# Reordering the first row pair of the seven-product output projection, with the block combinations for k = 6 and 7 re-timed to match

A Trainium2 kernel in Tile, reviewed for correctness before it was run.

## The reference

~~~python
import math
import jax, jax.numpy as jnp
from jax import lax
import numpy as np
D_MODEL = 2048
BATCH = 1
SEQ = 512
DEPTH = 1
CHUNK = 64
MEM_TOKENS = 256
NORM_EPS = 1e-6
GDN_HEAD_DIM = 128
GDN_WIDTH = D_MODEL // 2
GDN_HEADS = GDN_WIDTH // GDN_HEAD_DIM
GDN_CONV = 4
GDN_COLS = 4 * GDN_WIDTH + 2 * GDN_HEADS
RWKV_HEAD_DIM = 64
RWKV_WIDTH = D_MODEL - GDN_WIDTH
RWKV_HEADS = RWKV_WIDTH // RWKV_HEAD_DIM
RWKV_DECAY_RANK = 64
RWKV_AAA_RANK = 64
RWKV_GATE_RANK = 160
RWKV_GN_EPS = 64e-5
RWKV_COLS = 3 * RWKV_WIDTH + RWKV_DECAY_RANK + RWKV_AAA_RANK + RWKV_GATE_RANK
IN_PROJ_COLS = GDN_COLS + RWKV_COLS
XA_HEADS = 4
XA_HEAD_DIM = D_MODEL // XA_HEADS
D_FF = 4 * D_MODEL
kernel_name = "hybrid_gdn_rwkv7_xattn_block"
def _rmsnorm(x, gain, eps=NORM_EPS):
    xf = x.astype(jnp.float32)
    y = xf * lax.rsqrt(jnp.mean(xf * xf, axis=-1, keepdims=True) + eps)
    return (y * gain.astype(jnp.float32)).astype(x.dtype)
def _l2norm(x, eps=1e-6):
    return x * lax.rsqrt(jnp.sum(x * x, axis=-1, keepdims=True) + eps)
def _causal_depthwise_conv(x, w):
    K, C = w.shape
    return lax.conv_general_dilated(
        x, w[:, None, :].astype(x.dtype), window_strides=(1,),
        padding=((K - 1, 0),), dimension_numbers=("NWC", "WIO", "NWC"),
        feature_group_count=C)
def _token_shift(y):
    return jnp.pad(y, ((0, 0), (1, 0), (0, 0)))[:, :-1]
def _gated_delta_chunked(q, k, v, g, beta):
    B, T, H, Dk = q.shape
    Dv = v.shape[-1]
    NC = T // CHUNK
    def chunks4(t):
        return t.reshape(B, NC, CHUNK, H, t.shape[-1]).transpose(0, 3, 1, 2, 4)
    def chunks3(t):
        return t.reshape(B, NC, CHUNK, H).transpose(0, 3, 1, 2)
    qc, kc, vc = chunks4(q), chunks4(k), chunks4(v)
    bc = chunks3(beta)
    G = jnp.cumsum(chunks3(g), axis=-1)
    idx = jnp.arange(CHUNK)
    causal = idx[:, None] >= idx[None, :]
    strict = idx[:, None] > idx[None, :]
    diff = G[..., :, None] - G[..., None, :]
    gamma = jnp.where(causal, jnp.exp(jnp.where(causal, diff, 0.0)), 0.0)
    kb = kc * bc[..., None]
    vb = vc * bc[..., None]
    M = jnp.where(strict, jnp.einsum("bhnid,bhnjd->bhnij", kb, kc) * gamma, 0.0)
    eye = jnp.eye(CHUNK, dtype=q.dtype)
    rhs = jnp.concatenate([vb, kb * jnp.exp(G)[..., None]], axis=-1)
    sol = lax.linalg.triangular_solve(M + eye, rhs, left_side=True, lower=True,
                                      unit_diagonal=True)
    U, W = sol[..., :Dv], sol[..., Dv:]
    Aqk = jnp.einsum("bhnid,bhnjd->bhnij", qc, kc) * gamma
    q_dec = qc * jnp.exp(G)[..., None]
    G_last = G[..., -1]
    k_tail = kc * jnp.exp(G_last[..., None] - G)[..., None]
    def step(S, xs):
        U_c, W_c, qd, kt, A_c, gl = xs
        v_new = U_c - jnp.einsum("bhik,bhkv->bhiv", W_c, S)
        o = jnp.einsum("bhik,bhkv->bhiv", qd, S) + jnp.einsum("bhij,bhjv->bhiv", A_c, v_new)
        S = S * jnp.exp(gl)[..., None, None] + jnp.einsum("bhik,bhiv->bhkv", kt, v_new)
        return S, o
    xs = tuple(jnp.moveaxis(t, 2, 0) for t in (U, W, q_dec, k_tail, Aqk, G_last))
    S0 = jnp.zeros((B, H, Dk, Dv), q.dtype)
    _, o = lax.scan(step, S0, xs)
    return o.transpose(1, 0, 3, 2, 4).reshape(B, T, H, Dv)
def _gdn_group(y_g, conv_w, A_log, dt_bias, norm_w):
    B, T, _ = y_g.shape
    H, Dh, GW = GDN_HEADS, GDN_HEAD_DIM, GDN_WIDTH
    qkv = jax.nn.silu(_causal_depthwise_conv(y_g[..., :3 * GW], conv_w)).astype(jnp.float32)
    q, k, v = [t.reshape(B, T, H, Dh) for t in jnp.split(qkv, 3, axis=-1)]
    q = _l2norm(q) * (Dh ** -0.5)
    k = _l2norm(k)
    yf = y_g.astype(jnp.float32)
    z = yf[..., 3 * GW:4 * GW].reshape(B, T, H, Dh)
    a_dt = yf[..., 4 * GW:4 * GW + H]
    b = yf[..., 4 * GW + H:4 * GW + 2 * H]
    g = -jnp.exp(A_log.astype(jnp.float32)) * jax.nn.softplus(a_dt + dt_bias.astype(jnp.float32))
    beta = jax.nn.sigmoid(b)
    o = _gated_delta_chunked(q, k, v, g, beta)
    o = o * lax.rsqrt(jnp.mean(o * o, axis=-1, keepdims=True) + NORM_EPS)
    o = o * norm_w.astype(jnp.float32) * jax.nn.silu(z)
    return o.reshape(B, T, GW)
def _rwkv7_scan(r, w, k, v, a_vec, b_vec):
    B, T, H, N = r.shape
    def step(S, xs):
        r_t, w_t, k_t, v_t, a_t, b_t = xs
        Sa = jnp.einsum("bhvk,bhk->bhv", S, a_t)
        S = S * w_t[:, :, None, :] + Sa[..., :, None] * b_t[..., None, :] \
            + v_t[..., :, None] * k_t[..., None, :]
        return S, jnp.einsum("bhvk,bhk->bhv", S, r_t)
    xs = tuple(jnp.moveaxis(t, 1, 0) for t in (r, w, k, v, a_vec, b_vec))
    S0 = jnp.zeros((B, H, N, N), r.dtype)
    _, o = lax.scan(step, S0, xs)
    return jnp.moveaxis(o, 0, 1)
def _rwkv_group(y_r, mu, w0, w2, a0, a2, g2, k_k, k_a, r_k, ln_w, ln_b):
    B, T, _ = y_r.shape
    H, N, W = RWKV_HEADS, RWKV_HEAD_DIM, RWKV_WIDTH
    y = y_r.astype(jnp.float32)
    y = y + (_token_shift(y) - y) * mu.astype(jnp.float32)
    r, k, v = y[..., :W], y[..., W:2 * W], y[..., 2 * W:3 * W]
    o0 = 3 * W
    w_lo = y[..., o0:o0 + RWKV_DECAY_RANK]
    a_lo = y[..., o0 + RWKV_DECAY_RANK:o0 + RWKV_DECAY_RANK + RWKV_AAA_RANK]
    g_lo = y[..., o0 + RWKV_DECAY_RANK + RWKV_AAA_RANK:]
    w_log = -jax.nn.softplus(-(w0 + jnp.tanh(w_lo) @ w2)) - 0.5
    decay = jnp.exp(-jnp.exp(w_log))
    a = jax.nn.sigmoid(a0 + a_lo @ a2)
    g = jax.nn.sigmoid(g_lo) @ g2
    def heads(t):
        return t.reshape(B, T, H, N)
    kk = _l2norm(heads(k * k_k))
    k = k * (1.0 + (a - 1.0) * k_a)
    r_h, k_h, v_h, a_h = heads(r), heads(k), heads(v), heads(a)
    o = _rwkv7_scan(r_h, heads(decay), k_h, v_h, -kk, kk * a_h)
    mean = jnp.mean(o, axis=-1, keepdims=True)
    var = jnp.mean(jnp.square(o - mean), axis=-1, keepdims=True)
    o = ((o - mean) * lax.rsqrt(var + RWKV_GN_EPS)).reshape(B, T, W) * ln_w + ln_b
    bonus = jnp.sum(r_h * k_h * r_k, axis=-1, keepdims=True) * v_h
    return (o + bonus.reshape(B, T, W)) * g
def _cross_attention(hn, mn, wq, wk, wv, wo):
    B, T, D = hn.shape
    M = mn.shape[1]
    q = (hn @ wq).reshape(B, T, XA_HEADS, XA_HEAD_DIM)
    k = (mn @ wk).reshape(B, M, XA_HEADS, XA_HEAD_DIM)
    v = (mn @ wv).reshape(B, M, XA_HEADS, XA_HEAD_DIM)
    s = jnp.einsum("bthd,bmhd->bhtm", q, k).astype(jnp.float32) * (XA_HEAD_DIM ** -0.5)
    p = jax.nn.softmax(s, axis=-1).astype(hn.dtype)
    o = jnp.einsum("bhtm,bmhd->bthd", p, v).reshape(B, T, D)
    return o @ wo
def setup_inputs(seed: int = 0) -> dict:
    key = jax.random.key(seed)
    keys = jax.random.split(key, 32)
    counter = [0]
    def nk():
        counter[0] += 1
        return keys[counter[0] - 1]
    f32 = jnp.float32
    L, D = DEPTH, D_MODEL
    def nrm(shape, scale):
        return jax.random.normal(nk(), shape, f32) * scale
    def gain(shape):
        return 1.0 + nrm(shape, 0.02)
    x = nrm((BATCH, SEQ, D), 1.0)
    mem = nrm((BATCH, MEM_TOKENS, D), 1.0)
    norm_mix = gain((L, D))
    w_in = nrm((L, D, IN_PROJ_COLS), D ** -0.5)
    gdn_conv_w = nrm((L, GDN_CONV, 3 * GDN_WIDTH), GDN_CONV ** -0.5)
    gdn_A_log = jnp.log(jax.random.uniform(nk(), (L, GDN_HEADS), f32, 1.0, 16.0))
    dt = jnp.exp(jax.random.uniform(nk(), (L, GDN_HEADS), f32, math.log(1e-3), math.log(1e-1)))
    gdn_dt_bias = dt + jnp.log(-jnp.expm1(-dt))
    gdn_norm_w = gain((L, GDN_HEAD_DIM))
    rwkv_mu = jax.random.uniform(nk(), (L, RWKV_COLS), f32, 0.0, 1.0)
    rwkv_w0 = jax.random.uniform(nk(), (L, RWKV_WIDTH), f32, -6.0, -0.5)
    rwkv_w2 = nrm((L, RWKV_DECAY_RANK, RWKV_WIDTH), 0.2 * RWKV_DECAY_RANK ** -0.5)
    rwkv_a0 = nrm((L, RWKV_WIDTH), 0.1)
    rwkv_a2 = nrm((L, RWKV_AAA_RANK, RWKV_WIDTH), 0.5 * RWKV_AAA_RANK ** -0.5)
    rwkv_g2 = nrm((L, RWKV_GATE_RANK, RWKV_WIDTH), RWKV_GATE_RANK ** -0.5)
    rwkv_k_k = 0.85 + nrm((L, RWKV_WIDTH), 0.02)
    rwkv_k_a = gain((L, RWKV_WIDTH))
    rwkv_r_k = nrm((L, RWKV_HEADS, RWKV_HEAD_DIM), 0.1)
    rwkv_ln_w = gain((L, RWKV_WIDTH))
    rwkv_ln_b = nrm((L, RWKV_WIDTH), 0.01)
    w_out = nrm((L, D, D), D ** -0.5)
    norm_xattn = gain((L, D))
    norm_mem = gain((L, D))
    xattn_wq = nrm((L, D, D), D ** -0.5)
    xattn_wk = nrm((L, D, D), D ** -0.5)
    xattn_wv = nrm((L, D, D), D ** -0.5)
    xattn_wo = nrm((L, D, D), D ** -0.5)
    norm_mlp = gain((L, D))
    mlp_w_up = nrm((L, D, D_FF), D ** -0.5)
    mlp_w_down = nrm((L, D_FF, D), D_FF ** -0.5)
    norm_final = gain((D,))
    return {"x": x, "mem": mem, "norm_mix": norm_mix, "w_in": w_in,
            "gdn_conv_w": gdn_conv_w, "gdn_A_log": gdn_A_log, "gdn_dt_bias": gdn_dt_bias,
            "gdn_norm_w": gdn_norm_w, "rwkv_mu": rwkv_mu, "rwkv_w0": rwkv_w0,
            "rwkv_w2": rwkv_w2, "rwkv_a0": rwkv_a0, "rwkv_a2": rwkv_a2, "rwkv_g2": rwkv_g2,
            "rwkv_k_k": rwkv_k_k, "rwkv_k_a": rwkv_k_a, "rwkv_r_k": rwkv_r_k,
            "rwkv_ln_w": rwkv_ln_w, "rwkv_ln_b": rwkv_ln_b, "w_out": w_out,
            "norm_xattn": norm_xattn, "norm_mem": norm_mem, "xattn_wq": xattn_wq,
            "xattn_wk": xattn_wk, "xattn_wv": xattn_wv, "xattn_wo": xattn_wo,
            "norm_mlp": norm_mlp, "mlp_w_up": mlp_w_up, "mlp_w_down": mlp_w_down,
            "norm_final": norm_final}
def reference(x, mem, norm_mix, w_in, gdn_conv_w, gdn_A_log, gdn_dt_bias, gdn_norm_w,
              rwkv_mu, rwkv_w0, rwkv_w2, rwkv_a0, rwkv_a2, rwkv_g2, rwkv_k_k, rwkv_k_a,
              rwkv_r_k, rwkv_ln_w, rwkv_ln_b, w_out, norm_xattn, norm_mem, xattn_wq,
              xattn_wk, xattn_wv, xattn_wo, norm_mlp, mlp_w_up, mlp_w_down, norm_final):
    h = x
    for l in range(DEPTH):
        xn = _rmsnorm(h, norm_mix[l])
        y = xn @ w_in[l]
        o_gdn = _gdn_group(y[..., :GDN_COLS], gdn_conv_w[l], gdn_A_log[l],
                           gdn_dt_bias[l], gdn_norm_w[l])
        o_rwkv = _rwkv_group(y[..., GDN_COLS:], rwkv_mu[l], rwkv_w0[l], rwkv_w2[l],
                             rwkv_a0[l], rwkv_a2[l], rwkv_g2[l], rwkv_k_k[l], rwkv_k_a[l],
                             rwkv_r_k[l], rwkv_ln_w[l], rwkv_ln_b[l])
        mixed = jnp.concatenate([o_gdn, o_rwkv], axis=-1).astype(h.dtype)
        h = h + mixed @ w_out[l]
        h = h + _cross_attention(_rmsnorm(h, norm_xattn[l]), _rmsnorm(mem, norm_mem[l]),
                                 xattn_wq[l], xattn_wk[l], xattn_wv[l], xattn_wo[l])
        hn = _rmsnorm(h, norm_mlp[l])
        h = h + jnp.square(jax.nn.relu(hn @ mlp_w_up[l])) @ mlp_w_down[l]
    return _rmsnorm(h, norm_final)
_drawn_inputs = setup_inputs
def setup_inputs(seed=0):
    import zlib
    import numpy as np
    out = dict(_drawn_inputs(seed))
    spreads = {}
    factors = {'norm_mix': 2.906,
     'gdn_norm_w': 7.101,
     'rwkv_w2': 8.0,
     'rwkv_a0': 3.599,
     'rwkv_k_k': 39.607,
     'rwkv_k_a': 7.234,
     'rwkv_ln_w': 27.889,
     'rwkv_ln_b': 57.516,
     'norm_xattn': 8.0,
     'norm_mem': 8.0,
     'norm_mlp': 14.128,
     'norm_final': 8.135}
    for name, (base, spread) in spreads.items():
        noise = np.random.default_rng([zlib.crc32(name.encode()), seed]).standard_normal(out[name].shape)
        drawn = base * np.exp(spread * noise) if base else spread * noise
        out[name] = __import__('jax').numpy.asarray(drawn.astype(out[name].dtype))
    for name, factor in factors.items():
        out[name] = (out[name] * factor).astype(out[name].dtype)
    return out
~~~

## The kernel before

This version passed the check below.

Parts that the change does not touch are left out, as marked.

~~~python
import math
from contextlib import ExitStack
import numpy as np
import concourse.bass as bass
import concourse.tile as tile
from concourse import mybir
F32 = mybir.dt.float32
F32R = mybir.dt.float32r
AF = mybir.ActivationFunctionType
ALU = mybir.AluOpType
AX = mybir.AxisListType
PSUM = bass.MemoryType.PSUM
DRAM = bass.MemoryType.DRAM
P = 128
T = 512
M = 256
KD = 16
GH = 8
NIN = 59
C = math.exp(-0.5)
CST = {}
_off = 0
# ... lines 23 to 27 left out
NCST = _off
PRM = {}
# ... lines 30 to 36 left out
NPRM = _off
def constants():
    c = np.zeros((P, NCST), np.float32)
    def put(name, a):
        o, w = CST[name]
        c[:, o:o + w] = a
# ... lines 43 to 48 left out
    put("mA", np.tile(np.concatenate([st, inc], 1), (2, 1)))
# ... lines 50 to 53 left out
    put("lv64", np.concatenate([np.tile(level(64, 16 << l), (2, 1)) for l in range(2)], 1))
    put("cen", np.tile(np.eye(64) - 1.0 / 64, (2, 1)))
    put("sneg", -(i[:, None] < i[None, :]).astype(np.float32))
    put("mbias", np.where(i[:, None] <= i[None, :], 1e30, -1e30))
    put("rst64", np.tile((np.arange(512) % 64 != 0).astype(np.float32), (P, 1)))
    return c
def build(tc, I, out):
    nc = tc.nc
    V, S, GP, PE = nc.vector, nc.scalar, nc.gpsimd, nc.tensor
    es = ExitStack()
    pc = es.enter_context(tc.tile_pool(name="pc", bufs=1))
    pd = es.enter_context(tc.tile_pool(name="pd", bufs=1, space=DRAM))
    ps = es.enter_context(tc.tile_pool(name="ps", bufs=1, space=PSUM))
    pw = es.enter_context(tc.tile_pool(name="pw", bufs=1))
    pa = es.enter_context(tc.tile_pool(name="pa", bufs=1))
    pq_cm = tc.tile_pool(name="pq", bufs=1)
    pq = pq_cm.__enter__()
    prm = pc.tile([P, NPRM], F32, name="prm")
    nc.sync.dma_start(prm, I["prm"])
    NC0 = 256
    cst0 = pc.tile([P, NC0], F32, name="cst0")
    cst = pq.tile([P, NCST - NC0], F32, name="cst")
# ... lines 76 to 85 left out
    def cbias(v, nm):
        t = pc.tile([P, 1], F32, name=f"cb_{nm}")
# ... lines 88 to 108 left out
    NWR, NWS, NY = 3, 3, 4
# ... lines 110 to 135 left out
    CROSS = 150.0
    def tile_of(pool, shape, dt, tag, nm, bufs):
        t = pool.tile(shape, dt, tag=tag, name=nm, bufs=bufs)
# ... lines 139 to 159 left out
    SD = Lane(nc.sync, "SP", 0.0, 1500.0)
    SL, SM = Lane(nc.sync, "SP", wait=6000.0), Lane(nc.sync, "SP", margin=8000.0)
    DV, AC, GS, TE, SY = (Lane(e, k) for e, k in ((V, "DVE"), (S, "ACT"), (GP, "POOL"), (PE, "PE"), (nc.sync, "SP")))
# ... lines 163 to 302 left out
    mixd = [pd.tile([P, T], F32, name=f"mixd{i}", tag=f"mixd{i}") for i in range(16)]
    KQd = [pd.tile([P, 1024], F32, name=f"kqd{i}", tag=f"kqd{i}") for i in range(16)]
    VOd = [pd.tile([P, 8, 512], F32, name=f"vod{i}", tag=f"vod{i}") for i in range(4)]
    rstd = pc.tile([P, T], F32, name="rstd")
    pm_cm = tc.tile_pool(name="pm", bufs=1)
# ... lines 308 to 312 left out
    NSH = {"sr": 2, "st": 1, "sg": 2}
# ... lines 314 to 318 left out
    NSQ = (50, 51, 52, 53)
# ... lines 320 to 324 left out
    INSITU = ((3, 0), (3, 1))
    PRE = ((3, 0, 0),)
    GROUPS = [(e, m) for e in range(8) for m in range(2) if (e // 2, m) not in INSITU or (e // 2, m, e % 2) in PRE]
    A11, A21, A22, A12 = range(4)
    Sd = {(e, m, j): pd.tile([P, 2048], F32, name=f"sd{e}_{m}_{j}", tag=f"sd{e}_{m}_{j}")
          for e, m in GROUPS for j in ("s1", "s2", "s3", "s4")}
    NSET, PIECE, PRANK = 1, 410, 5
    todo = list(GROUPS)
    upto = {}
    def presum(e, m, c, n, d, LD=Lane(nc.sync, "SP", margin=5000.0), ST=SY):
        tt = lambda o, a, b, op=ALU.subtract: DV.tensor_tensor(out=o, in0=a, in1=b, op=op)
        src = I["w_dm"][e, m]
# ... lines 337 to 357 left out
    NKP, NKQ = 2 * NIN - 1, 2 * NIN - 1 + 2 * KD
# ... lines 359 to 443 left out
    XA = 8
# ... lines 445 to 469 left out
    dp = pq.tile([P, 28], F32, name="dp")
    omu, nA = dp[:, 0:27], dp[:, 27:28]
    hw0, ha0, hka, hgnw, hconv = (cols(n) for n in ("w0", "a0", "ka", "gnw", "conv"))
    onesr = pq.tile([P, P], F32R, name="onesr")
    bonesr = pq.tile([P, P], F32R, name="bonesr")
# ... lines 475 to 483 left out
    ybuf = [pm.tile([P, 515], F32, name=f"y{i}") for i in range(NY)]
# ... lines 485 to 623 left out
    wa = pq.tile([P, T], F32, name="wa")
    sgh, sgl, sst = (pq.tile([P, T], F32R, name=n) for n in ("sgh", "sgl", "sst"))
    RT = pq.tile([P, 4, 3, 8], F32, name="RT")
    Rd = pd.tile([64, T], F32, name="Rd", tag="Rd")
    def rows():
        R = tl("gE")
# ... lines 630 to 685 left out
    TAU = [0] * 4 + [1] * 4
# ... lines 687 to 690 left out
    WTz = pq.tile([P, 7, P], F32, name="WTz")
    BTz = pq.tile([P, 7, P], F32, name="BTz")
    TtG = pq.tile([P, 4, P], F32, name="TtG")
    bg = {(m, t): pd.tile([m * 4160], F32, name=f"bg{m}{t}", tag=f"bg{m}{t}") for m in (16, 8) for t in "TU"}
# ... lines 695 to 712 left out
    def inverse_blocks(nm, store, m, tags, temps, ready, out, moved=False):
        np_ = 4 * m
        nd = pd.tile([m * 4160], F32, name=f"nd{nm}", tag=f"nd{nm}")
# ... lines 716 to 736 left out
        for t, b in (("T", Td), ("U", Ud)):
            yield (Lane(nc.sync, "SP", wait=5000.0) if nm == "ri7" else SY).dma_start(views(bg[m, t])[1], b)
        SM_ = Lane(nc.sync, "SP", wait=3000.0, margin=8000.0) if nm == "ri7" else SM
        for t, dst in (("T", Tm), ("U", Tt)):
# ... lines 741 to 752 left out
    def inverse_levels(nm, Tm, Tt, N3, tags, big):
        v = lambda a: a[:, 0:256].rearrange("p (c t) -> p c t", t=64)
        col64 = lambda a, c: a[:, c * 64:c * 64 + 64]
        L, H = [(c, r) for c in (0, 1) for r in (0, 1)], [(c, r) for c in (2, 3) for r in (0, 1)]
        def prod(a, b, out, l, r):
            return TE.matmul(out[HALF[b]], l[HALF[a]], r[HALF[a]], start=True, stop=True)
        for l in range(2):
            mk = K("lv64")[:, l * 64:(l + 1) * 64].unsqueeze(1).broadcast_to([P, 2, 64])
            xt = tl(tags[0])
            X = v(xt)
# ... lines 763 to 767 left out
            A, B = psb(f"{nm}u{l}", "mg"), psb(f"{nm}t{l}", "mg")
# ... lines 769 to 788 left out
        Y = xt[:, 256:512]
# ... lines 790 to 795 left out
    def rwkv(j):
# ... lines 797 to 839 left out
        BK = tl("BK", shape=[P, 8, 2, 64])
        kE = short()
        yield DV.scalar_tensor_tensor(out=kE, in0=kk, scalar=0.5, in1=E2, op0=ALU.mult, op1=ALU.mult)
        AR = tl("AR", shape=[P, 8, 2, 64])
# ... lines 844 to 851 left out
        G = [tl(f"G{nm}", shape=[P, 8, P]) for nm in "AB"]
        GA, GB = G
# ... lines 854 to 859 left out
        CS = [slice(c * 64, (c + 1) * 64) for c in range(8)]
# ... lines 861 to 908 left out
        UV = tl("BK", shape=[P, 2, 512])
        U, VV = UV[:, 0], UV[:, 1]
# ... lines 911 to 931 left out
        for l in range(2):
            X = c3(tl("k"))
# ... lines 934 to 953 left out
        SWAP = ((slice(0, P), slice(0, P), slice(0, 256)), (hA, hB, slice(256, 512)), (hB, hA, slice(256, 512)))
# ... lines 955 to 1013 left out
        gh, gl, gs = lgs[:, 0:P], lgs[:, 2 * P:3 * P], lgs[0:96, P:2 * P]
        for n, (l, r) in enumerate(((gh, sgh), (gh, sgl), (gl, sgh), (gs, sst[0:96]))):
            yield TE.matmul(pg, l, r, start=n == 0, stop=n == 3)
        yield DV.tensor_tensor(out=cen, in0=cen, in1=sq, op=ALU.mult)
# ... lines 1018 to 1021 left out
        yield SL.dma_start(mixd[8 + j], cen)
    pre, SP_ = {}, Lane(nc.sync, "SP", 6000.0, 5000.0)
    def fetch(h):
        e = tl("gE")
        yield SP_.dma_start(e, Rd[h:h + 1, :].broadcast_to([P, T]))
        pre[h] = e
    def gdn(h):
# ... lines 1029 to 1058 left out
        E, B = pre.pop(h) if h else tl("gE"), tl("gqd")
# ... lines 1060 to 1063 left out
        EG = tl("gEG")
# ... lines 1065 to 1246 left out
    ph = es.enter_context(tc.tile_pool(name="ph", bufs=1, reuse_waits="tile"))
    hp = [ph.tile([P, 2, T], F32, tag=f"h{i}", name=f"h{i}", bufs=1) for i in range(8)]
    hres = [hp[k // 4 * 2 + k % 2][:, k // 2 % 2] for k in range(16)]
    def btile(nm, dt=F32R):
        return ph.tile([P, 512], dt, tag="actb", name=nm, bufs=24)
    def sl2(w=512):
        cnt[0] += 1
        return ph.tile([P, 512], F32, tag="sl", name=f"sl{cnt[0]}", bufs=3)[:, 0:w]
    pz_cm = tc.tile_pool(name="pz", bufs=1, reuse_waits="tile")
    pz = pz_cm.__enter__()
    HA, HB = slice(0, M), slice(M, 2 * M)
    comb = [[None] * 8 for _ in range(7)]
    B11, T1, T2, T3, T4, B22, B21 = range(7)
    def put(i, k, src):
        t = comb[i][k]
        S.copy(t[:, HA], src)
        V.tensor_tensor(out=t[:, HB], in0=src, in1=t[:, HA].bitcast(F32), op=ALU.subtract)
    def sub(o, a, b):
        V.tensor_tensor(out=o, in0=a, in1=b, op=ALU.subtract)
    def place(i, k, e, o):
        differ(i, e, o)
        put(i, k, block(i, e, o))
    def differ(i, e, o):
        if i == T1:
            sub(e[:, HA], e[:, HB], e[:, HA])
        elif i == T2:
            sub(e[:, HA], o[:, HB], e[:, HA])
        elif i == T3:
            sub(e[:, HB], o[:, HB], e[:, HB])
        elif i == T4:
            sub(e[:, HA], o[:, HA], e[:, HA])
    def block(i, e, o):
        return o[:, HB] if i == B22 else o[:, HA] if i == B21 else e[:, HB] if i == T3 else e[:, HA]
    pair = [None] * 8
    def stage(k):
        t = pz.tile([P, 1024], F32, tag="wraw2" if k < 6 else "ws", name=f"mx{k}", bufs=3 if k < 6 else 2)
        o = t[:, 512:1024] if k < 6 else rstd if k == 7 else ph.tile([P, T], F32, tag="acc", name="mxo6", bufs=1)
        pair[k] = t[:, 0:512], o
        for j in range(2):
            nc.sync.dma_start(pair[k][j], mixd[2 * k + j])
    def spread(*which):
        for i, k in which:
            comb[i][k] = (btile if k < 3 or i == B21 and k < 6 else act_tile)(f"ob{i}_{k}")
            place(i, k, *pair[k])
    order = tc.manual_schedule(engines={nc.vector.engine, nc.scalar.engine})
    order.__enter__()
    vhl = []
    vsteps = [("v", n, h) for n in range(KD) for h in range(2)] + \
             [("o", h * 4 + g, q) for h in range(4) for g in range(4) for q in range(2)]
    banks, wts = {}, {}
    def weights(s):
        kind, n, h = vsteps[s]
        src = I["wv"][n] if kind == "v" else I["wo"][n % 4, n // 4]
        wts[s] = wload(src[:, h * 1024:(h + 1) * 1024])
    def vmultiply(s):
        kind, n, h = vsteps[s]
        wh, wl = wts.pop(s)
        if kind == "v":
            if h == 0:
                banks[n] = psb(f"vp{n}", "mm", 2)
            pt = banks[n]
            for part in (0, 1) if h == 0 else (1, 0):
# ... lines 1309 to 1325 left out
    def leave(s):
# ... lines 1327 to 1329 left out
        if kind == "v":
            pt = banks.pop(n)
            if n % 2 == 0:
                hl = act_tile(f"vhi{n // 2}"), act_tile(f"vlo{n // 2}")
                vhl.extend([[x[:, i * M:(i + 1) * M] for x in hl] for i in range(2)])
            u, t = rstd[:, M:2 * M], sl2(M)
            S.copy(u, pt[:, M:2 * M])
            V.tensor_tensor(out=t, in0=pt[:, 0:M], in1=u, op=ALU.add)
            V.tensor_tensor(out=t, in0=t, in1=mrs, op=ALU.mult)
            parts[n] = t
            return
        for mt, pt in enumerate(banks.pop(n)):
            ev = sl2()
            S.copy(ev, pt)
            nc.scalar.dma_start(VOd[n % 4][:, n // 4 * 2 + mt, :], ev)
    parts = {}
    staged = {0: 0, 6: 1, 14: 2, 18: 3, 24: 4, 26: 6, 31: 5, 34: 7}
    made_at = {6 + 8 * k + x: [(i, k)] for k in range(3)
               for x, i in enumerate((B11, T1, B22, T2, B21, T3, None, T4)) if i is not None}
    made_at.update({33: [(B11, 3), (B11, 4)], 35: [(T1, 3), (B11, 5)], 37: [(T1, 4), (B11, 6)], 38: [(T1, 5)],
                    39: [(T1, 6), (B11, 7)], 41: [(T2, 3), (B21, 3)], 42: [(T1, 7)], 43: [(T2, 4), (B21, 4)],
                    45: [(T2, 5), (B21, 5)], 46: [(T2, 6)], 47: [(T2, 7)], 49: [(T3, 3)], 50: [(T3, 4)],
                    51: [(T3, 5)], 52: [(T3, 6)], 53: [(T3, 7)], 54: [(T4, 3)], 55: [(T4, 4)], 57: [(T4, 5)],
                    58: [(T4, 6)], 59: [(T4, 7), (B22, 3)], 61: [(B22, 4), (B22, 5)]})
    weights(0)
    for s in range(64):
        items = [(i, k) for i, k in made_at.get(s, ())]
        for i, k in items:
            comb[i][k] = (btile if k < 3 or i == B21 and k < 6 else act_tile)(f"ob{i}_{k}")
            differ(i, *pair[k])
        if s < 63:
            weights(s + 1)
        if s:
            leave(s - 1)
        if s > 1 and vsteps[s - 2][0] == "v" and vsteps[s - 2][2]:
            n = vsteps[s - 2][1]
            split(parts.pop(n), *vhl[n])
        if s in staged:
            stage(staged[s])
        srcs = [(comb[i][k], block(i, *pair[k])) for i, k in items]
        for t, x in srcs:
            S.copy(t[:, HA], x)
        for t, x in srcs:
            V.tensor_tensor(out=t[:, HB], in0=x, in1=t[:, HA].bitcast(F32), op=ALU.subtract)
        vmultiply(s)
    order.__exit__(None, None, None)
    leave(63)
    def finish(n, acc):
        if n == 0:
            S.activation(acc, hres[n], AF.Square)
        else:
            sq = sl2()
            S.activation(sq, hres[n], AF.Square)
            V.tensor_tensor(out=acc, in0=acc, in1=sq, op=ALU.add)
    hh_, hl_, sqsum = [], [], []
    def second(n):
        hi, lo = act_tile(f"hh{n}"), act_tile(f"hl{n}")
        split(hres[n], hi, lo, col("norm_xattn", n))
        hh_.append(hi)
        hl_.append(lo)
    def add(o, x, y, op=ALU.add):
        V.tensor_tensor(out=o, in0=x, in1=y, op=op)
    SEQ = (B11, T1, T2, B22, T3, B21, T4)
    BANK = {B11: "mx", T2: "mx", T3: "mx", T4: "mx", T1: "mg", B22: "mg", B21: "mm"}
    quads, xres, squares_, split_of, bank_of = {}, {}, {}, {}, {}
    def quad(p, i, z):
        cnt[0] += 1
        pool, tag = ((pw, "wraw"), (pz, "wraw2"))[z]
        quads[p, i] = t = pool.tile([P, 1024], F32, tag=tag, name=f"w{p}q{i}", bufs=3)
        nc.sync.dma_start(t, I["w_out"][p, i])
    def summing(p, nm):
        q = lambda x: quads[p, x]
        if nm == "s3":
            quads[p, nm] = q(1)
            return add(q(1), q(0), q(1), ALU.subtract)
        cnt[0] += 1
        quads[p, nm] = s = pz.tile([P, 1024], F32, tag="ws", name=f"ws_{cnt[0]}", bufs=2)
        if nm == "s1":
            add(s, q(1), q(2))
        elif nm == "s2":
            add(s, q("s1"), q(0), ALU.subtract)
        else:
            add(s, q(3), q("s2"), ALU.subtract)
    FROM = {B11: 0, T1: "s1", T2: "s2", B22: "s4", T3: "s3", B21: 3, T4: 2}
    def halved(p, i):
        cnt[0] += 1
        hi = pw.tile([P, 1024], F32R, tag="whi", name=f"whi{cnt[0]}", bufs=NWS)
        lo = pw.tile([P, 1024], F32R, tag="wlo", name=f"wlo{cnt[0]}", bufs=NWS)
        split_of[p, i] = hi, lo
        S.copy(hi, quads[p, FROM[i]])
    def rest(p, i):
        hi, lo = split_of[p, i]
        add(lo, quads[p, FROM[i]], hi.bitcast(F32), ALU.subtract)
    def block_product(p, i):
        hi, lo = split_of.pop((p, i))
        fresh = i in (B11, T1, B21)
        if fresh:
            bank_of[BANK[i]] = psb(f"op{p}_{i}", BANK[i])
        pt = bank_of[BANK[i]]
        flip = i in (T2, T3, T4)
        for low in (True, False) if flip else (False, True):
            for k in range(8):
                sl = slice(k * P, k * P + P)
                if low:
                    mm(pt[:, HA], lo[:, sl], comb[i][k][:, HA], start=False, stop=not flip and k == 7, again=True)
                else:
                    mm(pt, hi[:, sl], comb[i][k], start=fresh and k == 0, stop=flip and k == 7, again=True)
        return pt
    def taken(o, pt):
        S.copy(o, pt[:, HA])
        return lambda: add(o, o, pt[:, HB])
    def gained(o, pt):
        for h in (HA, HB):
            add(o, o, pt[:, h])
    def residual(p, j):
        c = hres[2 * p + j]
        add(c, c, xres.pop((p, j)))
    def square(p, j):
        c = hres[2 * p + j]
        if (p, j) == (0, 1):
            S.activation(sqsum[0], c, AF.Square)
        else:
            squares_[p, j] = sq = sl2()
            S.activation(sq, c, AF.Square)
    def squared(p, j):
        if (p, j) in squares_:
            add(sqsum[0], sqsum[0], squares_.pop((p, j)))
    ODD, EVEN = ((1, 0), (0, 1), (2, 0), (3, 0)), ((0, 1), (1, 1), (2, 1), (3, 0))
    PLACES = (((0, 0), (1, 0), (2, 1), (3, 1)),) + (ODD, EVEN) * 3 + (ODD,)
    done_in, loads = {0: 1, 1: 2, 3: 3, 2: 4}, {}
    hist = [[-1], [-1]]
    for p, places in enumerate(PLACES):
        for i, z in places:
            if p:
                loads.setdefault(max(0, *hist[z][:-2]), []).append((p, i, z))
            hist[z].append(7 * p + done_in[i])
    for i, z in PLACES[0]:
        quad(0, i, z)
    order = tc.manual_schedule(engines={nc.vector.engine, nc.scalar.engine, nc.tensor.engine})
    order.__enter__()
    summing(0, "s1")
    halved(0, B11)
    rest(0, B11)
    summing(0, "s2")
    halved(0, T1)
    rest(0, T1)
    for p in range(8):
        c11, c12, c21, c22 = (hres[2 * p + j][:, h] for j in range(2) for h in (HA, HB))
        for t, i in enumerate(SEQ):
            here = block_product(p, i)
            if t == 0:
                if p:
                    last = taken(hres[2 * p - 1][:, HA], before)
                halved(p, T2)
                if p:
                    summing(p, "s4")
                    last()
                    rest(p, T2)
            elif t == 1:
                last = taken(c11, before)
                if p == 0:
                    last()
                    rest(p, T2)
                    summing(p, "s4")
                    summing(p, "s3")
                else:
                    halved(p, B22)
                    summing(p, "s3")
                    last()
                    rest(p, B22)
            elif t == 2:
                last = taken(c22, before)
                if p == 0:
                    spread((B22, 6), (B22, 7))
                    last()
                    halved(p, B22)
                    rest(p, B22)
                    halved(p, T3)
                    rest(p, T3)
                else:
                    halved(p, T3)
                    residual(p - 1, 1)
                    last()
                    rest(p, T3)
                    square(p - 1, 1)
                    residual(p - 1, 0)
            elif t == 3:
                last = taken(c12, before)
                halved(p, B21)
                if p:
                    square(p - 1, 0)
                    squared(p - 1, 1)
                last()
                rest(p, B21)
                if p == 0:
                    spread((B21, 6), (B21, 7))
                    sqsum.append(ph.tile([P, T], F32, tag="acc", name="acc1", bufs=1))
                if p == 7:
                    second(0)
            elif t == 4:
                halved(p, T4)
                if p == 7:
                    second(1)
                gained(c12, before)
                rest(p, T4)
                if p < 7:
                    summing(p + 1, "s1")
            elif t == 5:
                if p < 7:
                    halved(p + 1, B11)
                else:
                    second(2)
                gained(c22, before)
                if p < 7:
                    rest(p + 1, B11)
                if p:
                    squared(p - 1, 0)
                for j in (1, 0):
                    xres[p, j] = sl2()
                    nc.sync.dma_start(xres[p, j], I["xT"][:, 2 * p + j, :])
            elif t == 6:
                if p < 7:
                    halved(p + 1, T1)
                    summing(p + 1, "s2")
                else:
                    second(3)
                gained(c11, before)
                if p < 7:
                    rest(p + 1, T1)
            for x in loads.get(7 * p + t, ()):
                quad(*x)
            before = here
    order.__exit__(None, None, None)
    last = taken(hres[15][:, HA], before)
    residual(7, 0)
    last()
    square(7, 0)
    residual(7, 1)
    squared(7, 0)
    square(7, 1)
    squared(7, 1)
    pz_cm.__exit__(None, None, None)
    pl_cm = tc.tile_pool(name="pl", bufs=1, reuse_waits="tile")
    pl = pl_cm.__enter__()
    def ctile(nm):
        return pl.tile([P, 512], F32R, tag="actc", name=nm, bufs=10)
    rcol = pc.tile([P, 4], F32, name="rcol")
    nrcol = pc.tile([P, 4], F32, name="nrcol")
    def norm():
        pcol = psb("pcol")
        for t in range(4):
            mm(pcol[:, t:t + 1], sqsum[0][:, t * P:(t + 1) * P], ones[:, 0:1])
        rsq(rcol, pcol[:, 0:4], 1.0 / 2048, b_eps6)
        V.tensor_scalar(out=rcol, in0=rcol, scalar1=512.0 ** -0.5, scalar2=None, op0=ALU.mult)
# ... lines 1584 to 1595 left out
    def softmax(t):
        g, pts, probs = turn[0]
        mx, nb, sm = (pl.tile([P, 2], F32, tag=f"{x}1", name=f"{x}{g}_{t}", bufs=4) for x in ("mx", "nb", "sm"))
        V.tensor_reduce(out=mx, in_=pts[t].rearrange("p (e m) -> p e m", m=M), axis=AX.X, op=ALU.max)
        V.tensor_scalar(out=nb, in0=mx, scalar1=nrcol[:, t:t + 1], scalar2=None, op0=ALU.mult)
        prs = [prob[g * 8 + t * 2 + e][:, 0:M] for e in range(2)]
        for e, pr in enumerate(prs):
            S.activation(pr, pts[t][:, e * M:(e + 1) * M], AF.Exp, bias=nb[:, e:e + 1], scale=rcol[:, t:t + 1],
                         accum_out=sm[:, e:e + 1])
        V.reciprocal(out=sm, in_=sm)
        for e, pr in enumerate(prs):
            V.tensor_scalar(out=pr, in0=pr, scalar1=sm[:, e:e + 1], scalar2=None, op0=ALU.mult)
        probs += prs
    def turned():
        g, _, probs = turn.pop(0)
        for e in range(2):
            for mt in range(2):
# ... lines 1613 to 1617 left out
                V.tensor_tensor(out=plo[kk], in0=pt, in1=phi[kk].bitcast(F32), op=ALU.subtract)
    spans = [(e, m, c, min(c + M, 2048)) for e, m in todo for c in range(upto.get((e, m, "s4"), 0), 2048, M)]
    held, made_ = [], []
    def fetched(s):
        e, m, c, n = spans.pop(0)
        b = [pl.tile([P, M], F32, tag=f"ds{i}", name=f"ds{s}_{i}", bufs=2)[:, 0:n - c] for i in range(4)]
        for i in (A21, A22, A11, A12):
            nc.sync.dma_start(b[i], I["w_dm"][e, m][i][:, c:n])
        held.append((e, m, c, n, b))
    def summed():
        e, m, c, n, (a11, a21, a22, a12) = held.pop(0)
        for j, o, x, y, op in (("s1", a22, a21, a22, ALU.add), ("s3", a21, a11, a21, ALU.subtract),
                               ("s2", a11, a22, a11, ALU.subtract), ("s4", a12, a12, a11, ALU.subtract)):
            V.tensor_tensor(out=o, in0=x, in1=y, op=op)
            made_.append((Sd[e, m, j][:, c:n], o))
# ... lines 1633 to 1635 left out
    def stored():
        while made_:
            nc.sync.dma_start(*made_.pop(0))
    for g in range(2):
        banks = (("mm", 2), ("mg", 2), ("mg", 2), ("mm", 2)), (("scr", 1), ("scg", 1), ("mx", 2), ("mx", 2))
        pts = [psb(f"sc{g}_{t}", *banks[g][t]) for t in range(4)]
        for n2 in range(8):
            cnt[0] += 1
            raw = pw.tile([P, 1024], F32, tag="wraw", name=f"kqr{cnt[0]}", bufs=NWR)
            for i in range(2):
                nc.sync.dma_start(raw[:, i * 512:(i + 1) * 512], KQd[2 * n2 + i][:, g * 512:(g + 1) * 512])
            wh = pw.tile([P, 1024], F32R, tag="whi", name=f"kqh{cnt[0]}", bufs=NWS)
            wl = pw.tile([P, 1024], F32R, tag="wlo", name=f"kql{cnt[0]}", bufs=NWS)
# ... lines 1649 to 1688 left out
    acc = ph.tile([P, T], F32, tag="acc", name="acc2", bufs=1)
    alloc(range(7))
    for n in range(KD):
# ... lines 1692 to 1694 left out
        else:
            pt = psb(f"at{n}", "mm", 2)
            gemm(pt, VOd[n // 4][:, :, (n % 4) * P:(n % 4 + 1) * P], 8, phi, plo)
        V.tensor_tensor(out=hres[n], in0=hres[n], in1=pt, op=ALU.add)
        if n == KD - 1:
            alloc([7])
        g = sl2()
        S.activation(g, hres[n], AF.Copy, scale=col("norm_mlp", n))
        if n % 2 == 0:
            ge = g
        if n % 2 == 0 and n < KD - 2:
            for i in (B11, T1):
                place(i, n // 2, ge, None)
        elif n % 2 == 1:
            for i in range(2, 7) if n < KD - 2 else (B11, B21, T1, T2, T4, T3, B22):
                place(i, n // 2, ge, g)
        finish(n, acc)
    pl_cm.__exit__(None, None, None)
    Ud = [pd.tile([P, 4, 2, M], F32, name=f"ud{i}", tag=f"ud{i}") for i in range(16)]
    pu_cm = tc.tile_pool(name="pu", bufs=1, reuse_waits="tile")
    pu = pu_cm.__enter__()
    Xd = [pd.tile([P, 4, 2, M], F32, name=f"xd{i}", tag=f"xd{i}") for i in range(4)]
# ... lines 1717 to 1723 left out
    SV = Lane(nc.scalar, "ACT")
    parted.update((slot.get(x.tensor.name, x.tensor.name), 1) for x in hp)
    def buffers(n, tag):
        return [pu.tile([P, 1024], F32, tag=tag, name=f"{tag}{i}", bufs=n) for i in range(n)]
    wfree = [wraw() for _ in range(NWR)] + buffers(3, "w2")
    spare = pu.tile([P, T], F32, tag="spare", name="spare", bufs=1)
    sfree, abtiles = buffers(2, "ws"), buffers(2, "ab")
    sfree_ = list(sfree)
    abfree, dfree = [abtiles[0][:, i * T:i * T + T] for i in range(2)], [abtiles[1]]
    parted.update((slot.get(x.tensor.name, x.tensor.name), 1) for x in abtiles + sfree)
    hfree = [wsplit() for _ in range(NWS)]
    cfree = [sl2() for _ in range(3)]
    tfree = []
    HW = {"mx": 2, "mm": 2, "mg": 2, "scr": 1, "scg": 1}
# ... lines 1738 to 1754 left out
    raws, sums, halves = {}, {}, {}
    def loads():
        for u in units:
            kind, e, m = u[:3]
# ... lines 1759 to 1765 left out
            if (e, m) in INSITU and u[1:] not in PRE:
                for ws in ((A11,), (A21, "s1", A22), (A12,)) if u == units[-1] else ((A11,), (A12,), (A21, "s1", A22)):
                    for x in xs(u):
                        f, z = 2 * e + x // 2, x % 2
                        for w in ws:
                            raws[u, w, x] = r = yield from take(wfree)
                            if w != "s1":
                                yield SY.dma_start(r, I["w_dm"][f, m, w][:, z * 1024:z * 1024 + 1024])
                                events.add(("raw", u, w, x))
                continue
            for i, w in order_of(u):
                for x in xs(u):
                    f, z = 2 * e + x // 2, x % 2
                    if isinstance(w, str):
                        yield lambda: upto.get((f, m, w), 0) == 2048
                    raws[u, i, x] = r = yield from take(wfree)
                    yield SY.dma_start(r, (Sd[f, m, w] if isinstance(w, str) else I["w_dm"][f, m, w])[:, z * 1024:z * 1024 + 1024])
                    events.add(("raw", u, i, x))
        events.add(("loaded",))
    def more(tag, olds):
        yield after("loaded")
        yield lambda: all(any(x is o for x in wfree) for o in olds)
        wfree[:] = [x for x in wfree if not any(x is o for o in olds)]
        pair = []
        for i, o in enumerate(olds):
            x = pu.tile([P, 1024], F32R, tag=tag, name=f"{tag}r{i}", bufs=2)
            slot[x.tensor.name], holder[o.tensor.name] = o.tensor.name, x.tensor.name
            pair.append(x)
        hfree.append(pair)
    def ready(*keys):
        return lambda: all(("raw",) + k in events or ("sum",) + k in events for k in keys)
    def order_of(u):
        if u == units[0]:
            return (B11, A11), (B21, A12), (T4, A22), (T1, "s1"), (T2, "s2"), (B22, "s4"), (T3, "s3")
        if u[0] == "u":
            return (B11, A11), (T1, "s1"), (T2, "s2"), (B21, A12), (T3, "s3"), (B22, "s4"), (T4, A22)
        if u == units[-1]:
            return (B11, A11), (T1, "s1"), (T2, "s2"), (B22, "s4"), (T3, "s3"), (B21, A12), (T4, A22)
        return (B11, A11), (B21, A12), (T2, "s2"), (T1, "s1"), (T3, "s3"), (B22, "s4"), (T4, A22)
    left = {}
    def release(u, i, lst=None):
        left[u, i] = left.get((u, i), {A11: 3, A21: 2, A22: 2, "s1": 2, "s2": 2}[i]) - 1
        if left[u, i] == 0:
            (wfree if lst is None else lst).append(raws[u, i] if lst is None else sums[u, i])
    def adds():
        for u in units:
            if u[0] == "d":
                continue
            yield ready((u, A21), (u, A22))
            sums[u, "s1"] = s1 = yield from take(sfree)
            yield tt(s1, raws[u, A21], raws[u, A22])
            events.add(("sum", u, "s1"))
            release(u, A22)
            yield ready((u, A11))
            sums[u, "s2"] = s2 = yield from take(sfree)
            yield tt(s2, s1, raws[u, A11], ALU.subtract)
            events.add(("sum", u, "s2"))
            release(u, A11)
            release(u, "s1", sfree)
            sums[u, "s3"] = a21 = raws[u, A21]
            yield tt(a21, raws[u, A11], a21, ALU.subtract)
            events.add(("sum", u, "s3"))
            release(u, A11)
            release(u, A21)
            yield ready((u, A12))
            yield after("cut", u, A12)
            sums[u, "s4"] = a12 = raws[u, A12]
            yield tt(a12, a12, s2, ALU.subtract)
            events.add(("sum", u, "s4"))
            release(u, "s2", sfree)
    def insitu():
        for u in units:
            if u[0] != "d" or u[1:3] not in INSITU or u[1:] in PRE:
                continue
            for x in xs(u):
                yield lambda: all(("raw", u, w, x) in events for w in (A11, A21, A22))
                a11, a21, a22, s1 = (raws[u, w, x] for w in (A11, A21, A22, "s1"))
                yield tt(s1, a21, a22)
                events.add(("sum", u, "s1", x))
                yield tt(a21, a11, a21, ALU.subtract)
                events.add(("sum", u, "s3", x))
                yield after("half", u, B11, x)
                yield tt(a11, s1, a11, ALU.subtract)
                events.add(("sum", u, "s2", x))
            for x in xs(u):
                yield after("half", u, T2, x)
                yield lambda: ("raw", u, A12, x) in events
                a11, a12 = (raws[u, w, x] for w in (A11, A12))
                if u == units[-1]:
                    yield tt(a11, a12, a11, ALU.subtract)
                else:
                    yield tt(a12, a12, a11, ALU.subtract)
                    wfree.append(a11)
                events.add(("sum", u, "s4", x))
    def splits():
        for u in units:
            if u[0] == "d" and u[1:3] in INSITU and u[1:] not in PRE:
                for i, w in order_of(u):
                    for x in xs(u):
                        yield (after("sum", u, w, x) if isinstance(w, str) else after("raw", u, w, x))
                        r = raws[u, {"s2": A11, "s3": A21, "s4": A11 if u == units[-1] else A12}.get(w, w), x]
                        halves[u, i, x] = hl = yield from take(hfree)
                        yield from cut(r, *hl)
                        events.add(("half", u, i, x))
                        if w == "s1":
                            yield after("sum", u, "s2", x)
                        if w not in (A11, "s2") and (w != A12 or u == units[-1]):
                            wfree.append(r)
                continue
# ... lines 1875 to 1883 left out
            for i, w in order_of(u):
# ... lines 1885 to 1888 left out
                events.add(("half", u, i))
                if w in ("s1", "s2"):
                    release(u, w, sfree)
                elif w == "s3":
                    release(u, A21)
                elif w == "s4":
                    wfree.append(raws[u, A12])
                elif w != A12:
                    release(u, w)
    def mmr(o, l, r, start=False, stop=False):
        return TE.matmul(o, l, r, start=start, stop=stop, skip_group_check=True)
    def multiply_():
        for u in units:
            kind, e, g = u[:3]
            if kind == "d":
                odd = units.index(u) % 2 == 0
                tags = {B21: ("mm", "mm"), T1: ("mg", "mg"), B22: ("mg", "mg")}
                for i, w in order_of(u):
                    tag = tags.get(i, ("scr", "scg") if odd else ("mx", "mx"))
                    fresh = i in (B11, B21, T1)
                    if fresh:
# ... lines 1910 to 1914 left out
                    else:
                        yield lambda: all(("snap", u, {T2: B11, T3: T2, T4: T3, B22: T1}[i], t) in events for t in range(2))
                    ends = u == units[-1] and i == T4
                    for x, ts in [(x, (t,)) for t in (0, 1) for x in xs(u)] if ends else [(x, (0, 1)) for x in xs(u)]:
# ... lines 1919 to 1921 left out
                        bh, bl = blocks[e, i, x]
                        for part, w_ in enumerate((hi, lo)):
                            for t in ts:
                                o = banks_of[u, tag[0], t][0]
# ... lines 1926 to 1939 left out
            for i, w in order_of(u):
                tag = {B21: "mm", T1: "mg", B22: "mg", T4: "scr" if first else "mx"}.get(i, "mx")
                if (u, tag) not in banks_of:
                    banks_of[u, tag] = yield from bank(tag, f"{tag}{kind}{e}_{g}")
                pt = banks_of[u, tag][0]
                fresh = i in (B11, B21, T1) or first and i == T4
                if not fresh:
                    yield after("snap", u, {T2: B11, T3: T2, T4: T3, B22: T1}[i])
                yield after("half", u, i)
                hi, lo = halves[u, i]
                flip = not first and (i in (T2, T4) or i == T3 and 8 < e < 30)
                for zs in (range(7), range(7, 8)) if first else (range(8),):
                    if flip:
                        for k in zs:
                            yield mmr(pt[:, HA], lo[:, k * P:k * P + P], comb[i][k][:, HA])
                    for k in zs:
                        w_ = hi[:, k * P:k * P + P]
# ... lines 1957 to 2109 left out
    ORDER = B11, B21, T2, T1, T3, B22, T4
# ... lines 2111 to 2174 left out
    cols5 = [ph.tile([P, 5], F32, tag=f"c5{t}", name=f"c5{t}", bufs=1) for t in range(4)]
    rows5 = [ph.tile([P, 2], F32, tag=f"r5{t}", name=f"r5{t}", bufs=1) for t in range(4)]
# ... lines 2177 to 2267 left out
def layout(inputs):
    a = {k: np.asarray(v) for k, v in inputs.items()}
    f = np.float32
    D = 2048
    GW = 1024
# ... lines 2273 to 2292 left out
    prm = np.zeros((P, NPRM), f)
    def put(name, arr, rows=slice(0, P)):
        o, n = PRM[name]
        prm[rows, o:o + n] = arr
# ... lines 2297 to 2342 left out
def kernel(**inputs):
# ... lines 2344 to 2347 left out
    aps = {n: nc.dram_tensor(f"in_{n}", v.shape, mybir.dt.from_np(v.dtype), kind="ExternalInput").ap()
           for n, v in arrays.items()}
    out = nc.dram_tensor("out_0_dram", (T, 2048), F32, kind="ExternalOutput").ap()
# ... lines 2351 to 2356 left out
~~~

## The change

The first row pair of the w_out product gets its own product order, `FIRST = (B11, B21, T1, T2, B22, T3, T4)`. The tensor engine can then run two products that use raw weight quadrants while the weight sums are still being formed. To support this, the B21 operands for k = 6 and 7 are made during the VO steps. T4 is left in place of B21 in the staging tile, so T4 and B22 for these two k can be copied out later without the e half. The later row pairs keep `SEQ`, and their branches lose the `p == 0` cases.

~~~diff
--- before.py
+++ after.py
@@ -1286,9 +1286,9 @@
             nc.sync.dma_start(pair[k][j], mixd[2 * k + j])
     def spread(*which):
         for i, k in which:
             comb[i][k] = (btile if k < 3 or i == B21 and k < 6 else act_tile)(f"ob{i}_{k}")
-            place(i, k, *pair[k])
+            put(i, k, pair[k][1][:, HB if i == B22 else HA])
     order = tc.manual_schedule(engines={nc.vector.engine, nc.scalar.engine})
     order.__enter__()
     vhl = []
     vsteps = [("v", n, h) for n in range(KD) for h in range(2)] + \
@@ -1349,9 +1349,9 @@
     made_at.update({33: [(B11, 3), (B11, 4)], 35: [(T1, 3), (B11, 5)], 37: [(T1, 4), (B11, 6)], 38: [(T1, 5)],
                     39: [(T1, 6), (B11, 7)], 41: [(T2, 3), (B21, 3)], 42: [(T1, 7)], 43: [(T2, 4), (B21, 4)],
                     45: [(T2, 5), (B21, 5)], 46: [(T2, 6)], 47: [(T2, 7)], 49: [(T3, 3)], 50: [(T3, 4)],
                     51: [(T3, 5)], 52: [(T3, 6)], 53: [(T3, 7)], 54: [(T4, 3)], 55: [(T4, 4)], 57: [(T4, 5)],
-                    58: [(T4, 6)], 59: [(T4, 7), (B22, 3)], 61: [(B22, 4), (B22, 5)]})
+                    58: [(B21, 6)], 59: [(B21, 7), (B22, 3)], 61: [(B22, 4), (B22, 5)]})
     weights(0)
     for s in range(64):
         items = [(i, k) for i, k in made_at.get(s, ())]
         for i, k in items:
@@ -1370,8 +1370,12 @@
         for t, x in srcs:
             S.copy(t[:, HA], x)
         for t, x in srcs:
             V.tensor_tensor(out=t[:, HB], in0=x, in1=t[:, HA].bitcast(F32), op=ALU.subtract)
+        for i, k in items:
+            if i == B21 and k > 5:
+                e, o = pair[k]
+                sub(o[:, HA], o[:, HA], e[:, HA])
         vmultiply(s)
     order.__exit__(None, None, None)
     leave(63)
     def finish(n, acc):
@@ -1454,77 +1458,103 @@
     def squared(p, j):
         if (p, j) in squares_:
             add(sqsum[0], sqsum[0], squares_.pop((p, j)))
     ODD, EVEN = ((1, 0), (0, 1), (2, 0), (3, 0)), ((0, 1), (1, 1), (2, 1), (3, 0))
-    PLACES = (((0, 0), (1, 0), (2, 1), (3, 1)),) + (ODD, EVEN) * 3 + (ODD,)
+    PLACES = (((0, 0), (3, 0), (1, 1), (2, 1)),) + (ODD, EVEN) * 3 + (ODD,)
     done_in, loads = {0: 1, 1: 2, 3: 3, 2: 4}, {}
     hist = [[-1], [-1]]
     for p, places in enumerate(PLACES):
         for i, z in places:
             if p:
                 loads.setdefault(max(0, *hist[z][:-2]), []).append((p, i, z))
-            hist[z].append(7 * p + done_in[i])
+            hist[z].append(7 * p + (done_in[i] if p else {0: 1, 3: 2, 1: 4, 2: 4}[i]))
     for i, z in PLACES[0]:
         quad(0, i, z)
     order = tc.manual_schedule(engines={nc.vector.engine, nc.scalar.engine, nc.tensor.engine})
     order.__enter__()
-    summing(0, "s1")
     halved(0, B11)
     rest(0, B11)
-    summing(0, "s2")
-    halved(0, T1)
-    rest(0, T1)
-    for p in range(8):
+    halved(0, B21)
+    rest(0, B21)
+    summing(0, "s1")
+    FIRST = (B11, B21, T1, T2, B22, T3, T4)
+    for t, i in enumerate(FIRST):
+        here = block_product(0, i)
+        c11, c12, c21, c22 = (hres[j][:, h] for j in range(2) for h in (HA, HB))
+        if t == 1:
+            last = taken(c11, before)
+            halved(0, T1)
+            last()
+            summing(0, "s2")
+            rest(0, T1)
+            halved(0, T2)
+            rest(0, T2)
+        elif t == 2:
+            summing(0, "s4")
+            halved(0, B22)
+            summing(0, "s3")
+            gained(c11, before)
+            rest(0, B22)
+        elif t == 3:
+            last = taken(c22, before)
+            spread((B22, 6), (B22, 7))
+            halved(0, T3)
+            last()
+            rest(0, T3)
+        elif t == 4:
+            last = taken(c12, before)
+            halved(0, T4)
+            last()
+            spread((T4, 6), (T4, 7))
+            rest(0, T4)
+        elif t == 5:
+            gained(c12, before)
+            summing(1, "s1")
+            halved(1, B11)
+            rest(1, B11)
+            sqsum.append(ph.tile([P, T], F32, tag="acc", name="acc1", bufs=1))
+            for j in (1, 0):
+                xres[0, j] = sl2()
+                nc.sync.dma_start(xres[0, j], I["xT"][:, j, :])
+        elif t == 6:
+            halved(1, T1)
+            summing(1, "s2")
+            gained(c22, before)
+            rest(1, T1)
+        for x in loads.get(t, ()):
+            quad(*x)
+        before = here
+    for p in range(1, 8):
         c11, c12, c21, c22 = (hres[2 * p + j][:, h] for j in range(2) for h in (HA, HB))
         for t, i in enumerate(SEQ):
             here = block_product(p, i)
             if t == 0:
-                if p:
-                    last = taken(hres[2 * p - 1][:, HA], before)
+                last = taken(hres[2 * p - 1][:, HA], before)
                 halved(p, T2)
-                if p:
-                    summing(p, "s4")
-                    last()
-                    rest(p, T2)
+                summing(p, "s4")
+                last()
+                rest(p, T2)
             elif t == 1:
                 last = taken(c11, before)
-                if p == 0:
-                    last()
-                    rest(p, T2)
-                    summing(p, "s4")
-                    summing(p, "s3")
-                else:
-                    halved(p, B22)
-                    summing(p, "s3")
-                    last()
-                    rest(p, B22)
+                halved(p, B22)
+                summing(p, "s3")
+                last()
+                rest(p, B22)
             elif t == 2:
                 last = taken(c22, before)
-                if p == 0:
-                    spread((B22, 6), (B22, 7))
-                    last()
-                    halved(p, B22)
-                    rest(p, B22)
-                    halved(p, T3)
-                    rest(p, T3)
-                else:
-                    halved(p, T3)
-                    residual(p - 1, 1)
-                    last()
-                    rest(p, T3)
-                    square(p - 1, 1)
-                    residual(p - 1, 0)
+                halved(p, T3)
+                residual(p - 1, 1)
+                last()
+                rest(p, T3)
+                square(p - 1, 1)
+                residual(p - 1, 0)
             elif t == 3:
                 last = taken(c12, before)
                 halved(p, B21)
-                if p:
-                    square(p - 1, 0)
-                    squared(p - 1, 1)
+                square(p - 1, 0)
+                squared(p - 1, 1)
                 last()
                 rest(p, B21)
-                if p == 0:
-                    spread((B21, 6), (B21, 7))
-                    sqsum.append(ph.tile([P, T], F32, tag="acc", name="acc1", bufs=1))
                 if p == 7:
                     second(0)
             elif t == 4:
                 halved(p, T4)
@@ -1541,10 +1571,9 @@
                     second(2)
                 gained(c22, before)
                 if p < 7:
                     rest(p + 1, B11)
-                if p:
-                    squared(p - 1, 0)
+                squared(p - 1, 0)
                 for j in (1, 0):
                     xres[p, j] = sl2()
                     nc.sync.dma_start(xres[p, j], I["xT"][:, 2 * p + j, :])
             elif t == 6:
~~~

## The check

The check is the build for the chip, then a run in the instruction-level simulator with its race detector on. The run must end, and the outputs must be finite and agree with the reference within bounds. The ways it can end:

A. it passes
B. a data race: two accesses to the same memory (SBUF, PSUM or DRAM) that nothing orders, a PSUM bank conflict among them
C. a semaphore race: a wait that different increments can meet, or an increment or clear that is not ordered with a wait and can change what the wait sees
D. deadlock or hang: instructions wait on each other for ever, whether the build finds the cycle, the simulator stops, or the run times out
E. NaN or inf turns up in an output or on the way
F. wrong values: finite, but they differ from the reference by more than the check allows
G. a read of memory that was never written or still holds another tile's data, or an access out of bounds
H. the build refuses the kernel: no space, an operand or instruction that the hardware rules do not allow, or a check of the builder such as low-precision accumulation
I. the chip stops the program with an error

## The review, before the run

**Algebra of the operands.** `differ` leaves T2 in `e[:, HA]`, and T4 is `o[:, HA] - e[:, HA]`. For k = 6 and 7, T2 is made at s = 46 and 47. B21 is copied at s = 58 and 59, then `sub(o[:, HA], o[:, HA], e[:, HA])` writes T4 over B21 after both readers of B21. `spread` now calls `put` from `pair[k][1]`, with HB for B22 and HA for T4. That is correct and does not apply `differ` twice.

**Staging tiles.** The "ws" tiles mx6 and mx7 are last read by the new `sub`, so `summing(0, "s1")` and `"s2"` may take their slots. mxo6 ("acc", one buffer) is last read by `spread((T4, 6), (T4, 7))` at t = 4. acc1 is requested at t = 5 and first written in the p = 1 pass. Safe.

**Activation slots.** 28 `act_tile` tiles are made before the loop and 4 by `spread`, as before. The 24 `btile` tiles are unchanged.

**Split slots (3 pairs).** Order of use is B11, B21, T1, T2, B22, T3, T4, then (1, B11) and (1, T1). Each fourth `halved` needs a product already emitted: T2 needs B11, B22 needs B21, T3 needs T1, T4 needs T2. No cycle in the manual order.

**"ws" slots (2).** s4 needs s1 released by `rest(0, T1)` at t = 1. s1 of p = 1 needs s2 released by s4 at t = 2. s2 of p = 1 needs s4 released by `rest(0, B22)`. Safe.

**Weight loads.** The new table gives quadrant 0 a last use at step 1, but `summing(0, "s3")` reads it at t = 2. The load `(1, 2, 0)` is therefore emitted one step early. It only waits for a slot and nothing before s3 needs it, so this costs time at most. The other entries match or are late.

**Operands ready before products.** B22 at t = 4 follows its `spread` at t = 3. T4 at t = 6 follows its `spread` and `rest` at t = 4. B21 at t = 1 has all eight k.

**PSUM banks.** This place deserves the least trust. `BANK` puts B11, T2, T3 and T4 in one "mx" tile; T1 and B22 share "mg"; B21 has "mm". Only `fresh = i in (B11, T1, B21)` takes a new tile. Every pass emits `here = block_product(0, i)` first and only then reads `before`, so adjacent products must use different banks.

- t = 1: read mx (B11), product in mm. Fine.
- t = 2: read mm, product in mg. c11 = P(B11) + P(B21). Fine.
- t = 3: read mg (T1), product in mx. Fine.
- t = 4: read mx (B11 + T2), product in mg. Fine.
- t = 5: read mg (T1 + B22), product in mx. c12 is complete. Fine.
- t = 6: the T4 product goes into mx, and then `gained(c22, before)` reads mx. `before` is T3's tile, which is the same tile.

In `SEQ`, B21 in "mm" stands between T3 and T4, so c22 is read before T4 accumulates. `FIRST` moves B21 away and leaves T3 and T4 adjacent in mx. Tile orders by the traced order, so the vector adds wait for the T4 matmuls. There is no race or bank collision; the sum simply has one term too many.

c22 should be P(T1) + P(B11) + P(T2) + P(T3), and it also receives P(T4). c21, taken from mx at p = 1, t = 0, is right.

The surplus is A22 times (B21 − T2), a combination of four activation blocks. If those blocks are comparable and independent, it is about 2 units against about 1.4 for a correct c22 of two block products. It lands in `hres[1][:, HB]`: 128 features for 256 tokens. Those tokens then pass through the cross-attention, the MLP with its large gain, and the final norm. No plausible bound absorbs this. All values stay finite.

**Bookkeeping for p ≥ 1.** The removed `if p` guards were true for every p from 1. `squared(0, 1)` finds no key and is skipped, and `square(0, 1)` writes acc1 first. Safe.

Chances: A 3%, B 1%, C 0%, D 3%, E 0%, F 91%, G 1%, H 1%, I 0%.

Forecast: F

## The result

The version gave wrong values.

~~~text
output 0 (1, 512, 2048): relative error 3.599e-01 (under 2e-2 is asked for); farthest at (0, 427, 1730): 12.175609588623047 for -13.344322204589844
~~~

## Why

The cause is the new order `FIRST = (B11, B21, T1, T2, B22, T3, T4)` together with the loop form kept from `SEQ`. In each pass `here = block_product(0, i)` is emitted first, and only then is `before` read. That works only if the new product and the one before it use different PSUM tiles.

`BANK` puts B11, T2, T3 and T4 in "mx". `block_product` takes a new tile only when `fresh = i in (B11, T1, B21)`. T2, T3 and T4 therefore accumulate with `start=False` onto the tile that B11 opened. Each result includes a partial sum of that tile, which has to be read at the right moment:

- c11 reads mx after B11.
- c12 reads mx after B11 + T2.
- c22 reads mx after B11 + T2 + T3.
- c21 reads mx after all four.

Four products in one tile leave three gaps, and each gap needs a product from another bank. There are exactly three such products: T1, B22 and B21. `SEQ` puts one in each gap. `FIRST` puts both B21 and T1 between B11 and T2, and B22 between T2 and T3. Nothing is left between T3 and T4.

At t = 5 the T3 product goes into mx, and `before` becomes that tile. At t = 6 the T4 product is emitted into the same tile, and then `gained(c22, before)` reads it. Tile orders accesses by the order in which the code makes them, so the vector adds wait for T4's matmuls. The tile then holds B11 + T2 + T3 + T4. With T1 from t = 3, c22 becomes T1 + B11 + T2 + T3 + T4, where T4 does not belong. Every access is ordered and every value is finite, so only the comparison objects.

The message agrees. In the first row pair c22 is `hres[1][:, HB]`, which covers tokens 256 to 511, and the farthest element is at token 427. Its feature, 1730, lies outside row block 1. That is expected, because the wrong residual of those tokens feeds the cross-attention, the MLP and the final norm.

The other parts of the change trace as consistent:

- B21 for k = 6 and 7 is copied before `sub(o[:, HA], o[:, HA], e[:, HA])` overwrites it.
- `spread` then takes T4 and B22 from the o tile without a second `differ`.
- c11, c12 and c21 of the first pair get the right terms.
- The passes for p ≥ 1 keep `SEQ`, and the dropped `if p` guards were always true there.

No repair is shown. The smallest one is to read c22 before T4 is issued. Just before `here = block_product(0, i)` in the `FIRST` loop, add `if t == 6: gained(c22, before)`, and delete that call from the t == 6 branch. `c22` and `before` are already bound by then. Tile would make T4's matmuls wait for the adds, which may stall the tensor engine. This removes the cause (not run).

An order with no adjacent mx products also exists. The kernel already has `ORDER = B11, B21, T2, T1, T3, B22, T4` in another part. Using it here would mean re-timing the reads of the partial sums and the preparation of weights and operands (not run).

The evidence does not split the 3.599e-01 into contributions. With no repaired run, it cannot exclude a second, smaller error.

## On a chip

Yes, a chip would give the same wrong sums: T4's matmuls add to the partial sum before the ordered vector read, and no error is raised. This rests on the code's order and on the Trainium skill's "PSUM — Partial Sum Buffer", by which a matmul without the first-in-group flag adds wherever earlier matmuls set the written bits.

## The review in hindsight

The forecast was right. The deciding step was to walk `FIRST` trip by trip, writing down for each t which bank the new product goes to and which bank `before` names. That exposed t = 6: "`before` is T3's tile, which is the same tile."

The review also separated this from a race: Tile orders the read after T4's matmuls, so the result is a surplus term and not a collision. It placed the damage in `hres[1][:, HB]`, and the farthest element, at token 427, lies in that half.

Its size estimate, "about 2 units against about 1.4", rested on assumed comparable and independent blocks and was not measured. The forecast did not need it.

The review did not state the general count: three gaps in mx, only three products from other banks, and two of them spent in the first gap. That count shows the fault from `FIRST`, `BANK`, the `fresh` rule and the loop's habit of emitting a product before reading `before`.

## What to carry to other kernels

When several results are partial sums of one PSUM accumulator, the order of products is also the schedule of reads. After reordering, write down for each step the bank written and the bank read, and check that each intermediate read is emitted before the next product into that bank. In a loop that issues the next product before draining the last one, two neighbours that accumulate in the same tile give a wrong sum wherever a read was meant to fall between them. Automatic ordering does not help: it follows the code's order faithfully, and no race is reported.
